# A change to a kernel

A Trainium2 kernel in raw Bass. Each change is traced through the code before it is run; then its result is given, and at the end why.

## The inputs

From the reference program:

~~~python
D_MODEL = 1024
BATCH = 1
SEQ = 256
DEPTH = 2
N_MIXERS = 2
HEAD_DIM = 64
N_HEADS = D_MODEL // HEAD_DIM
N_KV = 4
GQA = N_HEADS // N_KV
ROT_DIM = HEAD_DIM // 4
ROPE_THETA = 500000.0
NORM_EPS = 1e-6
Q_W = N_HEADS * HEAD_DIM
KV_W = N_KV * HEAD_DIM
CMP_LEN = 32
CMP_STRIDE = 16
CMP_HID = 4 * HEAD_DIM
SEL_BLOCK = 64
SEL_COUNT = 8
WINDOW = 256
NSA_Q_BLOCK = 32
NSA_IN = 2 * Q_W + 6 * KV_W + 3 * N_HEADS
MOBA_BLOCK = 256
MOBA_TOPK = 3
MOBA_Q_BLOCK = 8
MOBA_IN = 2 * Q_W + 2 * KV_W
N_A = (DEPTH + 1) // 2
N_B = DEPTH // 2
DEPTH_2 = 1
FFN_HIDDEN = 2816
FFN_RESIDUAL_WEIGHT = 0.5
MLA_HEADS = 8
MLA_NOPE_DIM = 64
MLA_ROPE_DIM = 32
MLA_V_DIM = 64
Q_LORA_RANK = 192
KV_LORA_RANK = 128
ROPE_THETA_2 = 10000.0
MAX_POS_OFFSET = 1024
FOX_HEADS = 8
FOX_HEAD_DIM = 64
FOX_WIDTH = FOX_HEADS * FOX_HEAD_DIM
FOX_BF_MIN = 1.0
FOX_BF_MAX = 6.0
MLA_WIDTH = MLA_HEADS * MLA_V_DIM
Q_BLOCK = 128
RMS_EPS = 1e-6
IN_WIDTH = sum(IN_SPLIT_SIZES)
_drawn_inputs = setup_inputs
def setup_inputs(seed=0):
    out = dict(first_inputs(seed))
    for name, value in second_inputs(seed + 1).items():
        if name != "x":
            out[name + "_2"] = value
    return out
def setup_inputs(seed=0):
    import zlib
    import numpy as np
    out = dict(_drawn_inputs(seed))
    spreads = {}
    factors = {'norm_g': 8.0,
     'ada_b': 5.153,
     'nsa_q_norm': 8.0,
     'nsa_k_norm': 8.0,
     'nsa_cmp_pe': 7.2,
     'nsa_cmp_b1': 8.0,
     'nsa_gate_b': 8.0,
     'moba_q_norm': 8.0,
     'moba_k_norm': 8.0,
     'ffn1_norm_2': 6.582,
     'mix_norm_2': 8.0,
     'mla_q_lat_norm_2': 8.0,
     'mla_kv_lat_norm_2': 22.754,
     'mla_q_nope_gain_2': 22.884,
     'mla_q_rope_gain_2': 27.446,
     'mla_k_nope_gain_2': 21.895,
     'mla_k_rope_gain_2': 32.736,
     'fox_q_gain_2': 8.0,
     'fox_k_gain_2': 8.0,
     'b_gate_2': 64.0,
     'ffn2_norm_2': 25.868}
    for name, (base, spread) in spreads.items():
        noise = np.random.default_rng([zlib.crc32(name.encode()), seed]).standard_normal(out[name].shape)
        drawn = base * np.exp(spread * noise) if base else spread * noise
        out[name] = __import__('jax').numpy.asarray(drawn.astype(out[name].dtype))
    for name, factor in factors.items():
        out[name] = (out[name] * factor).astype(out[name].dtype)
    return out
~~~

## The kernel

This version passes the check below. Parts that the changes do not touch are left out, as marked.

~~~python
import numpy as np
import concourse.bass as bass
from concourse import mybir
from concourse.alu_op_type import AluOpType as ALU
from contextlib import ExitStack
F32, F32R, I32 = mybir.dt.float32, mybir.dt.float32r, mybir.dt.int32
ACT = mybir.ActivationFunctionType
AX = mybir.AxisListType
P = 128
D = 1024
S = 256
TT = S // P
KT = D // P
HD = 64
# ... lines 15 to 21 left out
CJ = CMP_LEN // 2
MH, MN, MR = 8, 64, 32
MQ = MN + MR
# ... lines 25 to 32 left out
HALVES = (slice(0, 64), slice(64, 128))
# ... lines 34 to 44 left out
def unit_list():
# ... lines 46 to 52 left out
    heads = one("nsa_q0") + one("cmp_w1_0", CJ, 256, False) + one("nsa_q1")
# ... lines 54 to 68 left out
    units, at = [], 0
# ... lines 70 to 74 left out
    at, out = 0, {}
# ... lines 76 to 85 left out
ROT = 16
# ... lines 87 to 117 left out
    def at(self, key=0):
        return self.sem, self.values[key] if self.counted else 0
# ... lines 120 to 124 left out
    def wait_ge(self, sem, value):
        if self.met.get(sem.name, 0) < value:
            self.eng.wait_ge(sem, value)
            self.met[sem.name] = value
class Rehearsal:
    def then_inc(self, sem, by):
        return self
    def wait_ge(self, sem, value):
        return self
# ... lines 134 to 138 left out
def program(nc, wts, cols_d, rows_d, const_d, pos_d, gate_bias_d, x_d, out_d):
    units, _ = unit_list()
    of, size = {}, {}
    for u, (name, _, _, n, _, kt, _) in enumerate(units):
# ... lines 143 to 147 left out
    with ctx:
        def sb(name, shape, dt=F32, on=ctx):
            return on.enter_context(nc.sbuf_tensor(name, shape, dt))
        signals = []
        def signal(name, by=1):
            signals.append(Signal(ctx.enter_context(nc.semaphore(name)), by))
            return signals[-1]
# ... lines 155 to 186 left out
        def stat(n):
            used[0] += n
            assert used[0] <= 1012
            return stats[:, used[0] - n:used[0]]
# ... lines 191 to 195 left out
        mix = ExitStack()
# ... lines 197 to 225 left out
        tokq2 = sb("tok2_q", [P, TT, MH * MQ], on=mix2)
        tokk2 = sb("tok2_k", [P, TT, MH * MQ], on=mix2)
# ... lines 228 to 232 left out
        o2_hi, o2_lo = (sb(n, [P, KT, S], F32R, on=mix2) for n in ("o2_hi", "o2_lo"))
# ... lines 234 to 244 left out
        ffn2.close()
# ... lines 246 to 248 left out
        o_half = [banks[7][here, i * S:(i + 1) * S] for i, here in enumerate(HALVES)]
        fetched = [signal(f"w_raw{i}_in", 16) for i in range(NRAW)]
        eye_in, const_in, cols_in, pos_in, rows_in, x_in, bias0_in, bias1_in, out_stored = (
            signal(n, 16) for n in ("eye_in", "const_in", "cols_in", "pos_in", "rows_in", "x_in", "gate_bias0_in",
                                    "gate_bias1_in", "out_stored"))
        rounded, rested, streamed = (signal(n) for n in ("w_rounded", "w_rested", "w_streamed"))
        dve_step, act_step, pool_step = (signal(n) for n in ("dve_step", "act_step", "pool_step"))
        masks_done = signal("masks_done")
        filled, zeroed, cond_done, turns_reduced, cos_reduced, sin_done, cos_done, tables_done = (
            signal(n) for n in ("filled", "zeroed", "cond_done", "turns_reduced", "cos_reduced", "sin_done",
                                "cos_done", "tables_done"))
        ada_direct = signal("ada_direct")
# ... lines 261 to 267 stand in the diff
        hn_copied, hn_squared, hn_summed, hn_power, hn_scaled, hn_roped, heads_turned, heads_placed, mix_placed = (
            signal(n) for n in ("hn_copied", "hn_squared", "hn_summed", "hn_power", "hn_scaled", "hn_roped",
                                "heads_turned", "heads_placed", "mix_placed"))
        parity_even, parity_odd, tokens_paired, flat_done, cmp_used, gelu_done, cmp_down, kc_squared, kc_normed = (
            signal(n) for n in ("parity_even", "parity_odd", "tokens_paired", "flat_done", "cmp_used", "gelu_done",
                                "cmp_down", "kc_squared", "kc_normed"))
        kc_power, kc_doubled, kc_turned, kc_placed, vc_done, c_scored, c_masked, c_shifted, c_exped = (
            signal(n) for n in ("kc_power", "kc_doubled", "kc_turned", "kc_placed", "vc_done", "c_scored", "c_masked",
                                "c_shifted", "c_exped"))
        c_turned, pc_done, kc_rounded = signal("c_turned"), signal("pc_done"), signal("kc_rounded")
        gate_biased, gate_tanh, gates_turned, gates_done, z_tanh, z_done, v_done = (
            signal(n) for n in ("gate_biased", "gate_tanh", "gates_turned", "gates_done", "z_tanh", "z_done",
                                "v_done"))
        m_scored, m_reduced = signal("m_scored"), signal("m_reduced")
        scored, masked, shifted, exped, divided, p_turned, p_copied, valued = (
            signal(n) for n in ("scored", "masked", "shifted", "exped", "divided", "p_turned", "p_copied", "valued"))
        o_gated, o_rounded, o_rested, o_evicted, o_summed, o_turned, heads_rounded = (
            signal(n) for n in ("o_gated", "o_rounded", "o_rested", "o_evicted", "o_summed", "o_turned",
# ... lines 286 to 296 left out
        rs_headed, rs_rowed, g_scaled, fox_tail, g_tanh, mixed_fox, mixed_mla, mixed_sum, m_rounded, m_rested = (
            signal(n) for n in ("rs_headed", "rs_rowed", "g_scaled", "fox_tail", "g_tanh", "mixed_fox", "mixed_mla", "mixed_sum", "m_rounded", "m_rested"))
        heads = lambda z, tt, w: z[:, tt, 0:8 * w].rearrange("p (h d) -> p h d", d=w)
        kv = lambda tt, c0, n: tokk[:, tt, c0:c0 + n * HD].rearrange("p (h d) -> p h d", d=HD)
        qv = lambda j: lambda tt: tokq[:, tt, j * 512:(j + 1) * 512].rearrange("p (h d) -> p h d", d=HD)
        by_head = lambda z, d: z.rearrange("p (h d) -> p h d", d=d)
# ... lines 303 to 305 left out
        hn = {"nsa_kskw": head_norm(8, HD, 1, [(0, 4, turn_of["nsa_ks"], lambda tt: kv(tt, 0, 4)),
# ... lines 307 to 326 left out
        for s, per, branches, order in (("nsa", 2, slice(0, 2), (6, 2, 3, 4)), ("moba", 4, slice(0, 1), (6, 7, 4, 5))):
            nb = branches.stop
            for n in range(3 * NH // per):
# ... lines 330 to 332 left out
                fillings[s].append(dict(
                    t=t, bank=bank, all=banks[bank][:, :].rearrange("p (g n) -> p g n", n=wd), last=h0 + nh - 1,
                    mx=mx[:, t, h0:h0 + nh, :].rearrange("p h b -> p (h b)") if nb > 1 else mx[:, t, h0:h0 + nh, 0],
                    items=[(banks[bank][:, j * nb * wd:(j + 1) * nb * wd].rearrange("p (b n) -> p b n", b=nb),
                            qs[:, h, t * P:(t + 1) * P], kh[:, group(h), branches, 0:wd])
                           for j, h in enumerate(range(h0, h0 + nh))]))
        for i in range(8):
            h = i // 2 * 4 + i % 2
            slots["nsa"].append(dict(close=i // 2 if i % 2 else None, items=[
                dict(heads=(h, h + 2), keys=(group(h), br), mx=br, v=4 * br + group(h), part=1 + br) for br in range(2)]))
        for i in range(4):
            slots["moba"].append(dict(close=i, items=[
                dict(heads=(4 * i + e, 4 * i + 2 + e), keys=(group(4 * i + e), 0), mx=0, v=group(4 * i + e), part=e)
# ... lines 346 to 350 left out
            return [banks[b][:, 0:2 * n * (HD + 2)].rearrange("p (a b d) -> p a b d", a=2, b=n) for b in (7, 1)]
        def turned_items(e_):
            return (banks[4 + e_][:, :].rearrange("p (a s) -> p a s", a=2),
                    banks[6][:, e_ * S:(e_ + 1) * S].rearrange("p (a s) -> p a s", a=2))
        pair_factors = stat(4 * TT).rearrange("p (t a b) -> p t a b", t=TT, a=2)
        otok = tokq
        def head_items(w, scale, v0, kt0):
# ... lines 358 to 364 stand in the diff
        lat_ms, lat_rs = stat(TT * 3), stat(TT * 3)
        lat_v = (tmp[0], tmp[1], tmp[0])
        lat_cols = ((0, P, col("q_lat")[:, 0:1]), (P, QL - P, col("q_lat")[:, 1:2]), (QL, KVL, col("kv_lat")))
        def turned_tile(t, kp):
            return banks[((6, 7), (4, 5))[t][kp // 2]], kp % 2 * S
        direct = {0: (), 1: (3,), 2: (0,), 3: ()}
        last_row = {0: KT - 1, 1: KT - 3, 2: KT - 1, 3: KT - 1}
        def turned_x(i, kp):
            return banks[4 + (kp if i == 0 else kp % 3)]
        def tensor(e):
            w = Lane(e)
            def linear(name, pair, lhs, ready, tokens_out, free, k0=0, late=lambda k: [], between=None):
                hi, lo = lhs
                kts, n = size[name]
                pb, k = pairs[pair], 0
                for j, u in enumerate(of[name]):
# ... lines 381 to 389 left out
                    for t in range(TT if tokens_out else 0):
# ... lines 391 to 397 left out
                        mm.then_inc(*streamed((u, t)))
# ... lines 399 to 409 left out
                    if not tokens_out:
                        mm.then_inc(*streamed((u, 1)))
# ... lines 412 to 445 left out
            def norm_turns(i, free, kps=range(KT // 2)):
                for kp in kps:
                    b = turned_x(i, kp)
                    for t in range(TT):
                        w.wait_ge(*x_scaled.at((i, kp // 2, t)))
# ... lines 451 to 463 left out
            def q_turns(name, p2, bank, free):
# ... lines 465 to 468 left out
                turn(bank, [((pp * TT + tt) * P, tokq[:, tt, c0 + pp * P:c0 + (pp + 1) * P])
                            for pp in range(2) for tt in range(TT)]).then_inc(*heads_turned((name, p2)))
            def k_turns(name, br, bank, free):
                w.wait_ge(*hn_roped.at((name, 1, len(hn[name]["parts"]) - 1)))
                w.wait_ge(*hn_scaled.at((name, 1, len(hn[name]["parts"]) - 1)))
                w.wait_ge(*free)
                turn(bank, [((g2 * TT + tt) * P, tokk[:, tt, br * S + g2 * P:br * S + (g2 + 1) * P])
                            for g2 in range(2) for tt in range(TT)]).then_inc(*heads_turned((name, br)))
# ... lines 477 to 555 left out
            def pair_attention(s, v_ready, bank_free, hook):
# ... lines 557 to 576 left out
                for i in range(n + 3):
# ... lines 578 to 585 left out
                    pr = slots[s][i - 2]["close"] if 0 <= i - 2 < n else None
                    if pr is not None:
                        w.wait_ge(*(o_summed.at((s, i - 2)) if s == "nsa" else o_gated.at((s, pr))))
                        w.wait_ge(*bank_free[2](pr))
                        turn(banks[0], [((k * TT + tt) * P, otok[:, tt, (2 * pr + k) * P:(2 * pr + k + 1) * P])
                                        for k in range(2) for tt in range(TT)]).then_inc(*o_turned((s, pr)))
# ... lines 592 to 727 left out
            def tile_products(name, j, t, pair, lhs, ready, *free):
# ... lines 729 to 742 left out
                mm.then_inc(*streamed((u, t)))
            def tile_turns(t, free):
                for kp in range(KT // 2):
                    w.wait_ge(*x_scaled.at((1, kp // 2, t)))
# ... lines 747 to 821 left out
            def mix_turns(name, src, w_, h, bank, free):
                w.wait_ge(*free)
                turn(bank, [((j * TT + tt) * P, heads(src, tt, w_)[:, h + j, :])
                            for j in range(2) for tt in range(TT)]).then_inc(*heads_turned((name, h)))
# ... lines 826 to 852 left out
            for j in linear("fox_v", 1, (h_hi, h_lo), h_of(3), True, [hn_scaled.at(("fox_q", 1, 0))]):
                if j == 1:
                    fox_turns("fox_q", tokq2, 0, banks[6], lat_gained.at(0))
                    fox_turns("fox_q", tokq2, 2, banks[4], lat_gained.at(1))
                if j == 2:
                    fox_turns("fox_q", tokq2, 4, banks[5], lat_gained.at(2))
                    fox_turns("fox_q", tokq2, 6, banks[6], mix_placed.at(("fox_q", 0)))
            for i in range(4):
                b = (4, 5, 6, 4)[i]
                free = (mix_placed.at(("fox_q", 2)), mix_placed.at(("fox_q", 4)), mix_placed.at(("fox_q", 6)),
                        mix_placed.at(("fox_k", 0)))[i]
                fox_turns("fox_k", tokk2, 2 * i, banks[b], free)
            l_of = lambda k: [l_zeroed.at(1), l_rounded.at(k), l_rested.at(k)]
            whole(linear("mla_qn", 0, (l_hi, l_lo), l_of, True, [hn_scaled.at(("fox_k", 1, 0))]))
            whole(linear("mla_qr", 1, (l_hi, l_lo), l_of, True, [v_done.at(("fox", 1))]))
            whole(linear("mla_kn", 0, (l_hi, l_lo), l_of, True, [hn_copied.at(("mla_qn", 1))], k0=2))
# ... lines 869 to 875 stand in the diff
                for j in range(2):
                    yield from linear(f"br_fox{j}", j, (o2_hi, o2_lo), o_of("mix"), False, [g_scaled.at((2 + j, 1))],
                                      k0=4)
            gates_steps, fox_steps = gates_2(), branch_fox()
            def mla_turns(h, keys, free):
                if keys:
                    w.wait_ge(*hn_scaled.at(("mla_kn", 1, 0)))
                    w.wait_ge(*kr_spread.at(1))
                    mix_turns("mla_k", tokk2, MQ, h, banks[6], free)
                else:
                    for name in ("mla_qn", "mla_qr"):
                        w.wait_ge(*hn_scaled.at((name, 1, 0)))
                    w.wait_ge(*hn_roped.at(("mla_qr", 1, 0)))
                    mix_turns("mla_q", tokq2, MQ, h, banks[6], free)
            def mix_hook(i, step):
# ... lines 891 to 893 left out
                    next(gates_steps, None)
                if step == 2 and 5 <= i < 13:
                    mla_turns((i + 1) // 2 * 2 - 6, i % 2 == 0, p_copied.at(("mix", i - 4)))
                if step == 2 and 16 < i < 21:
                    next(fox_steps, None)
            attention("mix", mix_items, prob2_t,
                      lambda i: [mix_placed.at(("fox_q", 6)), mix_placed.at(("fox_k", 6))] if i < 8 else
# ... lines 901 to 907 stand in the diff
            for j in range(2):
                whole(linear(f"br_mla{j}", j, (o2_hi, o2_lo), o_of("mix"), False, [mixed_fox.at(2 * j + 1)]))
            residual("mix", ["mix_out0", "mix_out1"], 0, (h_hi, h_lo),
                     lambda k: [m_rounded.at(k // 2), m_rested.at(k // 2)],
                     [[mixed_mla.at(1)], [mixed_mla.at(3)]], 4, [masked.at(("mix", 14)), masked.at(("mix", 15))])
            feed_forward(2, 4, 0, "mix", [None, None, p_copied.at(("mix", 15))],
                         [[x_added.at(("mix", 0, 1))], [x_added.at(("mix", 1, 1))]], o_rested.at(("mix", 3)))
        def scalar(e):
            w = Lane(e)
            ahead = [0]
            def rounds(u, more=NSPLIT - 1):
                while ahead[0] <= min(u + more, len(units) - 1):
                    v = ahead[0]
                    ahead[0] += 1
                    if v in place:
                        i, c = place[v], units[v][2] * units[v][3]
                        w.wait_ge(*fetched[v % NRAW].at(v))
                        if i >= NSPLIT:
                            w.wait_ge(*streamed.at((split[i - NSPLIT], 1)))
                        e.activation(w_hi[i % NSPLIT][:, 0:c], raw[v % NRAW][:, 0:c],
                                     ACT.Copy).then_inc(*rounded(v))
            def copy(out, src, **more):
                return e.activation(out, src, ACT.Copy, **more)
# ... lines 931 to 936 left out
            def norm_scales(i, *after):
# ... lines 938 to 940 left out
                for j in range(2):
                    for t in range(TT):
                        half = slice(j * 512, (j + 1) * 512)
                        copy(scr[:, t, half], x[:, t, half], scale=norm_rs[i][:, t:t + 1]).then_inc(*x_scaled((i, j, t)))
# ... lines 945 to 961 left out
            def norm_rounds(i, kps=range(KT // 2), scale=None):
                for kp in kps:
                    k = 2 * kp
                    for kk in range(2):
                        w.wait_ge(*cols_in.at())
                        w.wait_ge(*x_turned.at((i, kp)))
                        copy(h_hi[:, k + kk, :], turned_x(i, kp)[:, kk * S:(kk + 1) * S],
                             scale=scale[:, k + kk:k + kk + 1]).then_inc(*h_rounded((i, k + kk)))
            def head_squares(name, *after):
                h = hn[name]
                d, c = h["dim"], h["heads"] * h["dim"]
                for at in after:
                    w.wait_ge(*at)
                for tt in range(TT):
                    w.wait_ge(*streamed.at((of[name][-1], tt)))
                    if name.startswith("fox"):
                        w.wait_ge(*rs_headed.at())
# ... lines 979 to 994 stand in the diff
                h = int(name[-1]) * 8 + 4 * p2
                w.wait_ge(*cols_in.at())
                w.wait_ge(*heads_turned.at((name, p2)))
                for i, here in enumerate(HALVES):
                    copy(qs[here, h:h + 4, :].rearrange("p (k i) s -> p i k s", i=2)[:, i, :, :],
                         bank[here, :].rearrange("p (k s) -> p k s", k=2),
                         scale=col(gain)[here, :]).then_inc(*heads_rounded((name, p2, i)))
            def k_places(name, gain, br, bank):
                w.wait_ge(*heads_turned.at((name, br)))
                for i, here in enumerate(HALVES):
                    for there in HALVES:
                        copy(kh[there, :, br, :].rearrange("p (k i) s -> p i k s", i=2)[:, i, :, :],
                             bank[here, :].rearrange("p (k s) -> p k s", k=2),
                             scale=col(gain)[here, :]).then_inc(*heads_rounded((name, br, i)))
            def scale_chunk(c, j):
                u = of[f"ada{c // 6}_{c % 6}"][j]
# ... lines 1011 to 1019 left out
            def z_half(name, pair, i):
                v = tmp[i]
                w.wait_ge(*streamed.at((of[name][-1], i if name.startswith("moba") else 1)))
                if i == 0:
                    w.wait_ge(*dve_free_tmp(name))
                e.activation(v[:, :], pairs[pair][i][:, :], ACT.Tanh, scale=0.5).then_inc(*z_tanh((name, i)))
# ... lines 1026 to 1028 left out
            def pair_attention(s, hook):
                n = len(slots[s])
                for i in range(n + 3):
# ... lines 1032 to 1041 left out
                    pr = slots[s][i - 2]["close"] if 0 <= i - 2 < n else None
                    if pr is not None:
                        w.wait_ge(*(o_gated if s == "nsa" else o_turned).at((s, pr)))
                        src = gated[:, :, :] if s == "nsa" else banks[0][:, :].rearrange("p (k s) -> p k s", k=2)
                        copy(o_hi[:, 2 * pr:2 * pr + 2, :], src).then_inc(*o_rounded((s, pr)))
                    hook(i, 1)
            def attention(s, items, sm, pt, hook):
# ... lines 1049 to 1059 stand in the diff
                        if j > 1:
                            w.wait_ge(*valued.at((s, j - 2)))
                        copy(pt[j % 2][:, :], banks[6][:, 0:3 * P]).then_inc(*p_copied((s, j)))
                    hook(i, 1)
                    if 0 <= i - 1 < n:
                        j = i - 1
                        m, it = sm[j % 4], items[j]
                        _, ng, su, _ = it["st"]
# ... lines 1068 to 1101 left out
            copy(mask_r[:, :], con("causal")[:, P:S]).then_inc(*masks_done())
            for tt in range(TT):
                w.wait_ge(*streamed.at((of["nsa_kcvc"][-1], tt)))
# ... lines 1105 to 1138 left out
            for j, u in enumerate(of["cmp_w1_1"]):
# ... lines 1140 to 1143 left out
                if j == 2:
                    w.wait_ge(*kc_turned.at())
                    copy(kc_hl[:, 0, :], banks[5][:, 0:P]).then_inc(*kc_rounded())
# ... lines 1147 to 1149 left out
            for j, u in enumerate(of["nsa_vsvw"]):
                rounds(u)
                if j == 1:
                    w.wait_ge(*cmp_down.at(1))
                    w.wait_ge(*zeroed.at(2))
                    for g in range(NKV):
                        gs = slice(g * CPAD, (g + 1) * CPAD)
                        copy(vc[gs, g, :], banks[6][gs, 0:HD]).then_inc(*vc_done(g))
# ... lines 1158 to 1162 left out
            for tt in range(TT):
                w.wait_ge(*streamed.at((of["nsa_vsvw"][-1], tt)))
                copy(tokv[:, tt, :, 0:HD], by_head(pairs[1][tt][:, :], HD)).then_inc(*v_done(("nsa", tt)))
# ... lines 1166 to 1170 left out
            def compressed_weights(tt):
                w.wait_ge(*c_shifted.at(tt))
                dst = scr[:, tt, 512:1024].rearrange("p (r g a n) -> p g r a n", r=4, g=2, a=2)
# ... lines 1174 to 1205 left out
            def tile_scales(t):
                w.wait_ge(*norm_power.at((1, t)))
                w.wait_ge(*c_turned.at(1))
                for j in range(2):
                    half = slice(j * 512, (j + 1) * 512)
                    copy(scr[:, t, half], x[:, t, half], scale=norm_rs[1][:, t:t + 1]).then_inc(*x_scaled((1, j, t)))
            def tile_round(t, kp):
                k, here = 2 * kp, slice(t * P, (t + 1) * P)
# ... lines 1214 to 1245 left out
            for tt in range(TT):
                w.wait_ge(*streamed.at((of["moba_kv"][-1], tt)))
                copy(tokv[:, tt, 0:NKV, 0:HD], by_head(pairs[1][tt][:, S:2 * S], HD)).then_inc(*v_done(("moba", tt)))
# ... lines 1249 to 1279 left out
            def feed_forward(f, i, p0):
                a_hi, _ = ffn_a[f]
# ... lines 1282 to 1285 left out
                def act_rounds(n):
                    w.wait_ge(*act_done.at((f, n)))
                    copy(a_hi[:, 2 * n:2 * n + 2, :], ffn_v[f][n % 2][:, :, :]).then_inc(*a_rounded((f, n)))
# ... lines 1289 to 1307 left out
            for tt in range(TT):
                w.wait_ge(*streamed.at((of["mix_lat"][-1], tt)))
                w.wait_ge(*norm_power.at(3))
                copy(lat[:, tt, :], pairs[0][tt][:, 0:LAT], scale=norm_rs[3][:, tt:tt + 1]).then_inc(*lat_in(tt))
# ... lines 1312 to 1326 left out
            for j, u in enumerate(of["fox_k"]):
                rounds(u)
                if j == 2:
                    for i, (_, n, _) in enumerate(lat_cols):
                        w.wait_ge(*lat_gained.at(i))
                        w.wait_ge(*l_zeroed.at(1))
                        copy(l_hi[0:n, i, :], lat_v[i][0:n, 0:S]).then_inc(*l_rounded(i))
            head_squares("fox_k", hn_summed.at(("fox_q", 1)))
            def mix_places(name, dst, w_, h, bank, gain, *after):
                for at in after:
                    w.wait_ge(*at)
                w.wait_ge(*heads_turned.at((name, h)))
                w.wait_ge(*tables_done.at(1))
                copy(dst[0:w_, h:h + 2, :].rearrange("p k t -> p (k t)"), bank[0:w_, :],
                     scale=gain[0:w_, :]).then_inc(*mix_placed((name, h)))
            for j, u in enumerate(of["fox_v"]):
                rounds(u)
                if j == 2:
                    mix_places("fox_q", q2_t, FK, 0, banks[6], fox_q_gain)
                    mix_places("fox_q", q2_t, FK, 2, banks[4], fox_q_gain)
                if j == 3:
                    mix_places("fox_q", q2_t, FK, 4, banks[5], fox_q_gain)
                    mix_places("fox_q", q2_t, FK, 6, banks[6], fox_q_gain)
            for tt in range(TT):
                w.wait_ge(*streamed.at((of["fox_v"][-1], tt)))
                copy(tokv2[:, tt, 512:1024], pairs[1][tt][:, :],
                     scale=norm_rs[3][:, tt:tt + 1]).then_inc(*v_done(("fox", tt)))
# ... lines 1354 to 1370 stand in the diff
            def gate_tanhs(j):
                w.wait_ge(*half_b_done.at())
                for k in range(4 * j, 4 * j + 4):
                    w.wait_ge(*g_scaled.at((j, k % 4 // 2)))
                    e.activation(gate2[:, k, :], gate2[:, k, :], ACT.Tanh, bias=half_b[:, k:k + 1],
                                 scale=0.5).then_inc(*g_tanh(k))
            def mix_hook(i, step):
                if step == 0 and 6 <= i < 14:
                    h = i // 2 * 2 - 6
                    if i % 2:
# ... lines 1381 to 1387 stand in the diff
                    gate_tanhs(i // 4 - 1)
                if step == 2 and 16 < i < 21:
                    rounds(fox_units[i - 17])
            attention("mix", mix_items, soft2, prob2_t, mix_hook)
            rounds(of["br_mla1"][1], 0)
            for j in range(2):
                for i in range(2):
                    k = 4 * j + 2 * i
                    v = tmp[i][:, :].rearrange("p (k s) -> p k s", k=2)
                    if i == 0:
                        rounds(of["mix_out0"][2 * j], 0)
                    w.wait_ge(*mixed_sum.at(k // 2))
                    copy(h_hi[:, k:k + 2, :], v, scale=0.5).then_inc(*m_rounded(k // 2))
            residual("mix", ["mix_out0", "mix_out1"], 4, hn_summed.at(("mla_kn", 1)), col("ffn2"))
            feed_forward(2, 4, 0)
        def vector(e):
            w = Lane(e)
            ahead = [0]
            def rests(u, more=NSPLIT - 2):
                while ahead[0] <= min(u + more, len(units) - 1):
                    v = ahead[0]
                    ahead[0] += 1
                    if v in place:
                        i, c = place[v], units[v][2] * units[v][3]
                        w.wait_ge(*rounded.at(v))
                        e.tensor_tensor(w_lo[i % NSPLIT][:, 0:c], raw[v % NRAW][:, 0:c],
                                        w_hi[i % NSPLIT][:, 0:c].bitcast(F32), ALU.subtract).then_inc(*rested(v))
# ... lines 1415 to 1433 left out
            def spread_rests(*kps):
                for kp in kps:
                    w.wait_ge(*h_rounded.at((0, 2 * kp + 1)))
                    w.wait_ge(*spread.at((0, kp)))
                    e.tensor_tensor(h_lo[:, 2 * kp:2 * kp + 2, :], tmp[kp % 2][:, :].rearrange("p (k t) -> p k t", k=2),
                                    h_hi[:, 2 * kp:2 * kp + 2, :].bitcast(F32),
                                    ALU.subtract).then_inc(*h_rested((0, 2 * kp), (0, 2 * kp + 1)))
            def norm_rests(i, gain, ks=range(KT)):
                for k in ks:
                    b = banks[4 + k // 2 % 3][:, (k % 2) * S:(k % 2 + 1) * S]
                    w.wait_ge(*h_rounded.at((i, k | 1)))
                    e.scalar_tensor_tensor(h_lo[:, k, :], b, gain[:, k:k + 1], h_hi[:, k, :].bitcast(F32), ALU.mult,
                                           ALU.subtract).then_inc(*h_rested((i, k)))
            def head_sums(name):
                h = hn[name]
                for tt in range(TT):
                    w.wait_ge(*hn_squared.at((name, tt)))
                    e.reduce_sum(h["ms"][:, tt * h["heads"]:(tt + 1) * h["heads"]],
                                 by_head(squares[:, tt, 0:h["heads"] * h["dim"]], h["dim"]),
                                 AX.X).then_inc(*hn_summed((name, tt)))
# ... lines 1454 to 1503 left out
            def z_products(name, j, pair, i):
                k = j * 4 + 2 * i
                dst = zs[:, k:k + 2, :].rearrange("p k t -> p (k t)")
                if name.startswith("moba"):
                    dst = z_tok[:, i, j * 512:(j + 1) * 512]
                w.wait_ge(*z_tanh.at((name, i)))
                e.scalar_tensor_tensor(dst, tmp[i][:, :], 1.0,
                                       pairs[pair][i][:, :], ALU.add, ALU.mult).then_inc(*z_done((name, i)))
            def residual(s, names, p0, scale, *after, norm=None):
                for at in after:
                    w.wait_ge(*at)
                for j, name in enumerate(names):
# ... lines 1516 to 1519 left out
                    for tt in range(TT):
                        o, b = x[:, tt, j * 512:(j + 1) * 512], pairs[p0[j]][tt]
                        w.wait_ge(*streamed.at((of[name][-1], tt)))
# ... lines 1523 to 1537 left out
            def pair_attention(s, hook):
# ... lines 1539 to 1572 left out
                for i in range(n + 3):
                    pr = slots[s][i - 2]["close"] if 0 <= i - 2 < n else None
# ... lines 1575 to 1583 left out
                    if pr is not None and s == "nsa":
                        w.wait_ge(*o_turned.at((s, pr)))
                        if pr:
                            w.wait_ge(*o_rested.at((s, pr - 1)))
                        e.scalar_tensor_tensor(gated[:, :, :], banks[0][:, :].rearrange("p (k s) -> p k s", k=2), 0.5,
                                               zs[:, 2 * pr:2 * pr + 2, :], ALU.mult, ALU.mult).then_inc(*o_gated((s, pr)))
                    hook(i, 0)
                    if pr is not None:
                        w.wait_ge(*o_rounded.at((s, pr)))
                        src = gated[:, :, :] if s == "nsa" else banks[0][:, :].rearrange("p (k s) -> p k s", k=2)
                        e.tensor_tensor(o_lo[:, 2 * pr:2 * pr + 2, :], src,
                                        o_hi[:, 2 * pr:2 * pr + 2, :].bitcast(F32), ALU.subtract).then_inc(*o_rested((s, pr)))
                    hook(i, 1)
            def attention(s, items, sm, hook):
# ... lines 1598 to 1609 stand in the diff
                        mx, ng, _, _ = it["st"]
                        w.wait_ge(*scored.at((s, j)))
                        if j > 3:
                            w.wait_ge(*p_turned.at((s, j - 4)))
                        step(e.tensor_tensor_reduce(m[:, 0:P], bank[:, 0:P], mask[:, P:S], 1.0, -3e38, ALU.add,
                                                    ALU.max, mx[:, 0:1]))
                        e.tensor_tensor_reduce(m[:, P:3 * P], bank[:, P:3 * P], mask, 1.0, -3e38, ALU.add, ALU.max,
                                               mx[:, 1:2]).then_inc(*masked((s, j)))
                    if 0 <= i - 2 < n:
                        _, _, su, rc = items[i - 2]["st"]
# ... lines 1620 to 1633 left out
            def q_rests(name, gain, p2, bank):
                h = int(name[-1]) * 8 + 4 * p2
                for i, here in enumerate(HALVES):
# ... lines 1637 to 1639 left out
                    e.scalar_tensor_tensor(lo, bank[here, :].rearrange("p (k s) -> p k s", k=2), col(gain)[here, :],
                                           hi.bitcast(F32), ALU.mult, ALU.subtract).then_inc(*heads_placed((name, p2)))
            def k_rests(name, gain, br, bank):
                for i, here in enumerate(HALVES):
# ... lines 1644 to 1646 left out
                    e.scalar_tensor_tensor(lo, bank[here, :].rearrange("p (k s) -> p k s", k=2), col(gain)[here, :],
                                           hi.bitcast(F32), ALU.mult, ALU.subtract).then_inc(*heads_placed((name, br)))
# ... lines 1649 to 1672 left out
            def rotation_tables():
# ... lines 1674 to 1692 left out
                e.tensor_tensor(fox_q_gain, col("fox_q"), con("fox_scale"), ALU.mult).then_inc(*tables_done(1))
# ... lines 1694 to 1718 left out
            for tt in range(TT):
                w.wait_ge(*streamed.at((of["nsa_kcvc"][-1], tt)))
# ... lines 1721 to 1758 left out
            for j, u in enumerate(of["cmp_w1_1"]):
                rests(u)
                if j == 0:
                    head_sums("nsa_q1")
                    w.wait_ge(*streamed.at((of["nsa_gate"][-1], 1)))
# ... lines 1764 to 1772 left out
            e.tensor_tensor(kc_hl[:, 1, :], banks[5][:, 0:P], kc_hl[:, 0, :].bitcast(F32),
                            ALU.subtract).then_inc(*kc_placed())
# ... lines 1775 to 1784 left out
            def compressed_shift(tt):
# ... lines 1786 to 1806 left out
                e.tensor_tensor(sv, sv, bcast(c_mx[tt].unsqueeze(2), [P, NH, CPAD]),
                                ALU.subtract).then_inc(*c_shifted(tt))
# ... lines 1809 to 1859 left out
            def half_gated(j, tt):
                w.wait_ge(*streamed.at((of[f"nsa_out{j}"][-1], tt)))
# ... lines 1862 to 1885 left out
            def tile_rest(t, kp):
                k, here = 2 * kp, slice(t * P, (t + 1) * P)
                w.wait_ge(*h_rounded.at((1, k, t)))
                e.tensor_tensor(h_lo[:, k:k + 2, here], tmp[t][:, kp % 2 * S:(kp % 2 + 1) * S].rearrange(
                    "p (k t) -> p k t", k=2), h_hi[:, k:k + 2, here].bitcast(F32),
                                ALU.subtract).then_inc(*h_rested((1, k, t), (1, k + 1, t)))
# ... lines 1892 to 1971 left out
            def feed_forward(f, i, p0):
                a_hi, a_lo = ffn_a[f]
                def scaled(n):
                    banks_, row_ = pairs[(p0 + n) % 2], bcast(rs_row[i][:, :].unsqueeze(1), [P, 2, S])
                    w.wait_ge(*streamed.at((of[f"ffn{f}_up{n}"][-1], 1)))
# ... lines 1977 to 1987 left out
                def act_rests(n):
                    w.wait_ge(*a_rounded.at((f, n)))
                    e.tensor_tensor(a_lo[:, 2 * n:2 * n + 2, :], ffn_v[f][n % 2][:, :, :],
                                    a_hi[:, 2 * n:2 * n + 2, :].bitcast(F32), ALU.subtract).then_inc(*a_rested((f, n)))
# ... lines 1992 to 2014 left out
            w.wait_ge(*streamed.at((of["ffn1_down1"][-1], 1)))
# ... lines 2016 to 2024 left out
            for j, u in enumerate(of["fox_q"]):
# ... lines 2026 to 2035 left out
                if j == 2:
                    w.wait_ge(*f_logged.at())
                    e.scalar_tensor_tensor(f, f, 0.0, s1, ALU.min, ALU.subtract).then_inc(*f_done())
# ... lines 2039 to 2044 left out
            for j, u in enumerate(of["fox_k"]):
# ... lines 2046 to 2052 left out
                if j == 2:
                    def rest(i):
                        n = lat_cols[i][1]
                        w.wait_ge(*l_rounded.at(i))
                        e.scalar_tensor_tensor(l_lo[0:n, i, :], lat_v[i][0:n, 0:S], 1.0, l_hi[0:n, i, :].bitcast(F32),
                                               ALU.mult, ALU.subtract).then_inc(*l_rested(i))
# ... lines 2059 to 2069 left out
                if j == 3:
                    head_scales("fox_q")
            for j, u in enumerate(of["fox_v"]):
                rests(u)
                if j == 0:
                    head_sums("fox_k")
                if j == 3:
# ... lines 2077 to 2086 stand in the diff
            def fox_mixes(j):
                for i in range(2):
                    k = 4 * j + 2 * i
                    w.wait_ge(*streamed.at((of[f"br_fox{j}"][-1], 1)))
                    w.wait_ge(*g_tanh.at(8 + k + 1))
                    w.wait_ge(*kr_spread.at(1))
                    e.scalar_tensor_tensor(mixed[:, k:k + 2, :], gate2[:, 8 + k:10 + k, :], 1.0,
                                           pairs[j][i][:, :].rearrange("p (k s) -> p k s", k=2), ALU.add,
                                           ALU.mult).then_inc(*mixed_fox(2 * j + i))
            def gate_scales(j):
                for i in range(2):
                    k = 4 * j + 2 * i
                    w.wait_ge(*streamed.at((gate_units[4 * j + 3], 1)))
                    w.wait_ge(*rs_rowed.at())
                    e.tensor_tensor(gate2[:, k:k + 2, :], pairs[j % 2][i][:, :].rearrange("p (k s) -> p k s", k=2),
                                    bcast(rs_row[3][:, :].unsqueeze(1), [P, 2, S]), ALU.mult).then_inc(*g_scaled((j, i)))
# ... lines 2103 to 2114 left out
            def split_sums(j):
                for i in range(2):
# ... lines 2117 to 2119 left out
                    e.scalar_tensor_tensor(h_lo[:, k:k + 2, :], v, 0.5, h_hi[:, k:k + 2, :].bitcast(F32), ALU.mult,
                                           ALU.subtract).then_inc(*m_rested(k // 2))
            for j in range(2):
# ... lines 2123 to 2127 left out
                for i in range(2):
                    k = 4 * j + 2 * i
                    w.wait_ge(*streamed.at((of[f"br_mla{j}"][-1], 1)))
# ... lines 2131 to 2144 left out
        def gpsimd(e):
# ... lines 2146 to 2150 left out
            def rope(v, cs, sn, n, dim, done, key, *after):
                half = dim // 2
# ... lines 2153 to 2227 left out
            w.wait_ge(*streamed.at((of["ffn1_down1"][-1], 1)))
# ... lines 2229 to 2238 left out
            def fox_tails(name, src, one, sums):
                for tt in range(TT):
                    v, cu = heads(src, tt, FK), decay[:, 2, tt, :].unsqueeze(2)
                    w.wait_ge(*sums_done.at())
                    w.wait_ge(*streamed.at((of["ffn1_down1"][-1], 1)))
# ... lines 2244 to 2256 left out
            for tt in range(TT):
                k1 = lat[:, tt, QL + KVL:QL + KVL + MR].unsqueeze(1)
                w.wait_ge(*kr_done.at(tt))
                w.wait_ge(*heads_turned.at(("fox_k", 6)))
                e.tensor_copy(heads(tokk2, tt, MQ)[:, :, MN:MQ],
                              bcast(k1, [P, MH, MR])).then_inc(*kr_spread(tt))
            head_ropes("mla_qr")
            norm(4)
        def sync(e):
            w = Lane(e)
            def fetch(u):
                _, _, m, n, _, _, at = units[u]
# ... lines 2269 to 2302 left out
            for j in range(2):
                for tt in range(TT):
                    half = slice(j * 512, (j + 1) * 512)
                    w.wait_ge(*x_added.at(("ffn2", j, tt)))
                    e.dma_start(rows_of[:, tt, half], x[:, tt, half]).then_inc(*out_stored((j, tt)))
            w.wait_ge(*out_stored.at((1, 1)))
        for engine in (tensor, scalar, vector, gpsimd, sync):
# ... lines 2310 to 2369 left out
    for name, k, m, n, _, _, at in units:
# ... lines 2371 to 2373 left out
def packed_columns(a):
# ... lines 2375 to 2394 left out
    pair = lambda gain: column(ones(ROT), gain[ROT:], ones(ROT), gain[ROT:])
# ... lines 2396 to 2416 left out
    at = np.arange(NKV)[:, None] * CPAD + np.arange(NCMP)[None, :]
# ... lines 2418 to 2434 left out
~~~

## The check

Each version is built for the chip and then run in the instruction-level simulator with its race detector on. The run must end, and the outputs must be finite and agree with the reference within bounds. A version can fail by a data race, a semaphore race, a deadlock, NaN or inf, wrong values, a read of memory that it has not written, or a refusal by the build. The simulator fills memory that was never written with NaN and refuses most reads of bytes that still belong to an earlier tile.

## Change 1, to the kernel above

~~~diff
--- before.py
+++ after.py
@@ -261,7 +261,7 @@
         ada_scaled, ada_summed, ada_mac, ada_turned, ada_cols, ada_done, gate_row_done = (
             signal(n) for n in ("ada_scaled", "ada_summed", "ada_mac", "ada_turned", "ada_cols", "ada_done",
                                 "gate_row_done"))
-        x_scaled = signal("x_scaled")
+        x_scaled, keys_copied = signal("x_scaled"), signal("keys_copied")
         squared, norm_mean, norm_power, diag_done, x_turned, modulated, spread, h_rounded, h_rested = (
             signal(n) for n in ("squared", "norm_mean", "norm_power", "diag_done", "x_turned", "modulated",
                                 "h_spread", "h_rounded", "h_rested"))
@@ -358,7 +358,7 @@
             return [dict(q=lambda t, h=h: q2_t[0:w, h, t * P:(t + 1) * P], k=lambda n, h=h: k2_t[0:w, h, 0:n],
                          v=lambda j, h=h: tokv2[:, j, v0 + h // 2 * P:v0 + (h // 2 + 1) * P], scale=scale,
                          out=o_acc[:, (h % 2) * S:(h % 2 + 1) * S],
-                         close=kt0 + h // 2 if h % 2 else None, st=[stat(TT) for _ in range(4)])
+                         pair=kt0 + h // 2, half=h % 2, st=[stat(TT) for _ in range(4)])
                     for h in range(8)]
         mix_items = head_items(FK, 1.0, 512, 4) + head_items(MQ, MQ ** -0.5, 0, 0)
         parts = ((0, QL), (QL, KVL), (QL + KVL, MR))
@@ -869,7 +869,7 @@
             whole(linear("mla_v", 1, (l_hi, l_lo), l_of, True, [hn_copied.at(("mla_qr", 1))], k0=2))
             def gates_2():
                 for j, name in enumerate(("gate_mla0", "gate_mla1", "gate_fox0", "gate_fox1")):
-                    free = ([hn_copied.at(("mla_kn", 1))], [v_done.at(("mla", 1))], [g_scaled.at((0, 1))],
+                    free = ([keys_copied.at(("mla_kn", 1))], [v_done.at(("mla", 1))], [g_scaled.at((0, 1))],
                             [g_scaled.at((1, 1))])[j]
                     yield from linear(name, j % 2, (h_hi, h_lo), h_of(3), False, free)
             def branch_fox():
@@ -901,7 +901,7 @@
                       [mix_placed.at(("mla_k", (i - 8) // 2 * 2))],
                       lambda j: [v_done.at(("fox" if j < 8 else "mla", 1))],
                       [mix_placed.at(("fox_k", 6)), mix_placed.at(("fox_k", 2)), mix_placed.at(("fox_k", 4))],
-                      lambda j: o_rested.at(("mix", 4 + j // 2 - 1 if j < 10 else j // 2 - 5)) if j > 1 else
+                      lambda j: o_rested.at(("head", j - 2)) if j > 1 else
                       o_evicted.at(("moba", 3)), mix_hook)
             whole(gates_steps)
             whole(fox_steps)
@@ -979,16 +979,23 @@
                     e.activation(by_head(squares[:, tt, 0:c], d), by_head(h["pair"][tt][:, 0:c], d), ACT.Square,
                                  scale=rs_head[:, tt:tt + 1] if name.startswith("fox") else
                                  d ** -0.5).then_inc(*hn_squared((name, tt)))
-            def head_copies(name, dst, *after):
+            def head_copies(name, *after):
                 h = hn[name]
+                (_, _, _, dst), = h["parts"]
                 d, c = h["dim"], h["heads"] * h["dim"]
                 for at in after:
                     w.wait_ge(*at)
                 for tt in range(TT):
                     w.wait_ge(*streamed.at((of[name][-1], tt)))
                     copy(dst(tt), by_head(h["pair"][tt][:, 0:c], d)).then_inc(*hn_copied((name, tt)))
+            def copied_squares(name, *after):
+                h = hn[name]
+                (_, _, _, dst), = h["parts"]
+                d, c = h["dim"], h["heads"] * h["dim"]
+                for at in after:
+                    w.wait_ge(*at)
                 for tt in range(TT):
-                    w.wait_ge(*hn_copied.at((name, tt)))
+                    w.wait_ge(*(keys_copied if name == "mla_kn" else hn_copied).at((name, tt)))
                     e.activation(by_head(squares[:, tt, 0:c], d), dst(tt), ACT.Square,
                                  scale=d ** -0.5).then_inc(*hn_squared((name, tt)))
             def q_places(name, gain, p2, bank):
@@ -1049,11 +1056,10 @@
                 n = len(items)
                 for i in range(n + 6):
                     hook(i, 0)
-                    if 0 <= i - 6 < n and items[i - 6]["close"] is not None:
-                        pr = items[i - 6]["close"]
+                    if 0 <= i - 6 < n:
+                        pr, here, o = items[i - 6]["pair"], HALVES[items[i - 6]["half"]], o_half[items[i - 6]["half"]]
                         w.wait_ge(*valued.at((s, i - 6)))
-                        for here, o in zip(HALVES, o_half):
-                            copy(o2_hi[here, pr, :], o).then_inc(*o_rounded((s, pr)))
+                        copy(o2_hi[here, pr, :], o).then_inc(*o_rounded((s, pr), ("head", i - 6)))
                     if 0 <= i - 4 < n:
                         j = i - 4
                         w.wait_ge(*p_turned.at((s, j)))
@@ -1354,17 +1360,17 @@
             for i in range(4):
                 mix_places("fox_k", k2_t, FK, 2 * i, banks[(4, 5, 6, 4)[i]], col("fox_k"))
             rounds(of["mla_qn"][0])
-            head_copies("mla_qn", lambda tt: heads(tokq2, tt, MQ)[:, :, 0:MN], hn_summed.at(("fox_k", 1)),
-                        heads_turned.at(("fox_q", 6)))
+            head_copies("mla_qn", heads_turned.at(("fox_q", 6)))
+            head_copies("mla_qr")
+            copied_squares("mla_qn", hn_summed.at(("fox_k", 1)))
             rounds(of["mla_qr"][0])
-            head_copies("mla_qr", lambda tt: heads(tokq2, tt, MQ)[:, :, MN:MQ], hn_summed.at(("mla_qn", 1)))
             rounds(of["mla_kn"][0])
-            head_copies("mla_kn", lambda tt: heads(tokk2, tt, MQ)[:, :, 0:MN], hn_summed.at(("mla_qr", 1)),
-                        heads_turned.at(("fox_k", 6)))
-            rounds(of["mla_v"][0])
             for tt in range(TT):
                 w.wait_ge(*streamed.at((of["mla_v"][-1], tt)))
                 copy(tokv2[:, tt, 0:512], pairs[1][tt][:, :]).then_inc(*v_done(("mla", tt)))
+            copied_squares("mla_qr", hn_summed.at(("mla_qn", 1)))
+            rounds(of["mla_v"][0])
+            copied_squares("mla_kn", hn_summed.at(("mla_qr", 1)))
             gate_names = ("gate_mla0", "gate_mla1", "gate_fox0", "gate_fox1")
             gate_units = [(j, n, u) for j, name in enumerate(gate_names) for n, u in enumerate(of[name])]
             fox_units = [u for j in range(2) for u in of[f"br_fox{j}"]]
@@ -1381,7 +1387,7 @@
                         mix_places("mla_k", k2_t, MQ, h, banks[6], col("mla_k"))
                     else:
                         mix_places("mla_q", q2_t, MQ, h, banks[6], col("mla_q"), scored.at(("mix", h + 1)))
-                if step == 2 and i < 16:
+                if step == (1 if i > 3 else 2) and i < 16:
                     j, n, u = gate_units[i]
                     rounds(u)
                 if step == 2 and i in (4, 8, 12, 16):
@@ -1598,12 +1604,11 @@
                 n, mask = len(items), con("causal")
                 w.wait_ge(*const_in.at())
                 for i in range(n + 6):
-                    pr = items[i - 6]["close"] if 0 <= i - 6 < n else None
-                    if pr is not None:
-                        w.wait_ge(*o_rounded.at((s, pr)))
-                        for here, o in zip(HALVES, o_half):
-                            e.tensor_tensor(o2_lo[here, pr, :], o, o2_hi[here, pr, :].bitcast(F32),
-                                            ALU.subtract).then_inc(*o_rested((s, pr)))
+                    if 0 <= i - 6 < n:
+                        pr, here, o = items[i - 6]["pair"], HALVES[items[i - 6]["half"]], o_half[items[i - 6]["half"]]
+                        w.wait_ge(*o_rounded.at(("head", i - 6)))
+                        e.tensor_tensor(o2_lo[here, pr, :], o, o2_hi[here, pr, :].bitcast(F32),
+                                        ALU.subtract).then_inc(*o_rested((s, pr), ("head", i - 6)))
                     if 0 <= i - 1 < n:
                         j = i - 1
                         it, bank, m = items[j], banks[4 + j % 2], sm[j % 4]
@@ -2077,10 +2082,15 @@
                     head_scales("fox_k")
             rests(of["mla_qn"][0])
             rests(of["mla_qr"][0])
+            w.wait_ge(*heads_turned.at(("fox_k", 6)))
+            for tt in range(TT):
+                w.wait_ge(*streamed.at((of["mla_kn"][-1], tt)))
+                e.tensor_copy(heads(tokk2, tt, MQ)[:, :, 0:MN],
+                              by_head(hn["mla_kn"]["pair"][tt][:, 0:MH * MN], MN)).then_inc(*keys_copied(("mla_kn", tt)))
+            rests(of["mla_kn"][0])
             head_sums("mla_qn")
-            rests(of["mla_kn"][0])
+            rests(of["mla_v"][0])
             head_sums("mla_qr")
-            rests(of["mla_v"][0])
             head_sums("mla_kn")
             gate_units = [u for name in ("gate_mla0", "gate_mla1", "gate_fox0", "gate_fox1") for u in of[name]]
             fox_units = [u for j in range(2) for u in of[f"br_fox{j}"]]
~~~

### Trace

1. The hunks, in order.
- A new semaphore `keys_copied`.
- `head_items`: `close` becomes `pair=kt0 + h // 2, half=h % 2`.
- `gates_2`: the first gate on pair 0 is freed by `keys_copied` (mla_kn, 1).
- Tensor attention: the accumulator wait becomes `o_rested.at(("head", j - 2))`.
- `head_copies` is split; `copied_squares` reads the SBUF copy and writes `squares`.
- Scalar attention: one half of bank 7 is copied to `o2_hi` per head, under two keys.
- Scalar order: qn and qr copies, qn squares, `mla_v` copies, qr squares, kn squares.
- Scalar `mix_hook`: rounds move to step 1 for i > 3.
- Vector attention: one half of `o2_lo` per head.
- Vector: copies mla_kn from pair 0 to `tokk2`, then rests and sums reordered.

2. `keys_copied`. VectorE increments it at tt 0 and 1, giving values 1 and 2. Readers are `gates_2` (key 1) and the kn squares. No wait on `hn_copied` for `mla_kn` remains in the printed lines. The copy reads PSUM and writes SBUF in fp32, which VectorE may do. It waits for `heads_turned` (fox_k, 6), the last fox read of `tokk2`, and for `streamed` of the last kn unit per tile. GpSimd's `kr_spread` writes columns MN:MQ, while this copy writes 0:MN, so their bytes are disjoint.

3. Pair reuse. mla_qn and mla_kn use pair 0; kn waits for `hn_copied` (mla_qn, 1). mla_qr and mla_v use pair 1; v waits for `hn_copied` (mla_qr, 1). The old squares already read `dst(tt)`, so they do not hold PSUM. Gate 0 on pair 0 waits for the vector copy, and gate 1 on pair 1 for `v_done`. These accumulators are all released by a completed reader.

4. `squares` and `tokq2`. Could a squares write overtake a sum? qn squares wait for `hn_summed` (fox_k, 1), qr squares for qn sums, kn squares for qr sums. The qr copies carry no wait on `tokq2` themselves, but the same queue has already waited for `heads_turned` (fox_q, 6) in the qn copies. Their columns differ from the qn columns. Both buffers are covered.

5. Could the new order deadlock? VectorE waits for `streamed` mla_kn before summing qn. TensorE needs for it the qn copies and the kn weights: `rests(of["mla_qr"][0])` looks ahead by `NSPLIT - 2`, and scalar `rounds(of["mla_qr"][0])` by `NSPLIT - 1`. The value of NSPLIT and the unit counts are left out. If each of these products is one unit and NSPLIT is 3, kn is rested by the qr call, and v by the kn call before `head_sums("mla_qn")`. ScalarE waits for `streamed` mla_v, which needs `hn_copied` (mla_qr, 1), issued earlier. Nothing printed closes a cycle.

6. Hook move. At scalar i = 4, `rounds(gate unit 4)` runs before exp of item 3. It may wait for `streamed` of an earlier split unit, consumed by the tensor hooks at earlier iterations. Those do not need exp 3 as far as printed: the tensor turn in iteration i is of item i-4, since `mla_turns` there frees bank 6 by `p_copied.at(("mix", i - 4))`. No cycle shows.

7. Keys and counts. Each head increments `o_rounded` and `o_rested` once, with both ("mix", pair) and ("head", j). Multiple keys on one increment already exist in `h_rested((0, 2 * kp), (0, 2 * kp + 1))`. The pair key is named twice; the storage of `values` is left out. If the later value stands, `o_of("mix")` waits for the odd head, as needed.

8. Bank 7 before the change. `o_half` is `banks[7][here, i * S:(i + 1) * S]`: both halves lie in one 2 KiB bank, columns 0:256 and 256:512. Heads 0 and 1 were both valued before ScalarE read anything, and head 2 waited for `o_rested` of the pair. TensorE writes and readers of the bank were therefore disjoint in time.

9. Bank 7 after it. Head j's value waits for ("head", j-2) only. Head 0: ScalarE waits `valued` (mix, 0) and reads partitions 0:64, columns 0:256, at its iteration 6. Head 1 (j = 1) waits for `o_evicted` (moba, 3) and `v_done` (fox, 1), plus its own `p_copied` (mix, 1). Its lhs is `tokv2` with 128 columns, so its output spans partitions 0:128, including the quadrants being read, at columns 256:512 of the same bank. The definition of `o_acc` is left out, but `o_half` reads its result from bank 7.

10. Does another wait order the two? `p_copied(1)` is issued at scalar iteration 5, ahead of the head 0 copy at iteration 6. `p_copied(2)` is behind that copy, but head 1 does not need it for its data. If TensorE values item i-5 in iteration i, its turn there is of item i-4 = 2, which needs bank 6 free through `p_copied(1)`; that wait gives no order, though `mla_turns` in the same iteration waits for `p_copied(2)` and so orders ScalarE's read, not VectorE's. The exact value offset is in left-out lines.

11. Middle trip: head 8 waits for ("head", 6) and `p_copied(8)`, issued at scalar iteration 12; the copy of head 7 comes at iteration 13. It may still be reading partitions 64:128. Last trip: head 15 waits for ("head", 13) and `p_copied(15)`, scalar iteration 19; the copy of head 14 is at iteration 20. No turn of a seventeenth item exists, so even a later tensor offset gives no turn-based order here. VectorE's subtraction of head 14 also reads bank 7 and is not waited for either. The fox hooks wait on weights rounded with lookahead, which the printed lines do not tie to these reads.

12. Is this a fault, the bytes being disjoint? The Trainium skill's PSUM page states that two engines on the same bank and quadrant at once collide, disjoint columns included, reads and writes alike, and that the guard must be by bank and quadrant. The kernel's own `norm_rests` waits for `h_rounded.at((i, k | 1))`, both halves of a bank, before reading either. ScalarE reading head j+1 beside VectorE on head j uses opposite partition halves, which is harmless. The TensorE write against either reader is not.

13. `has_written` bits. The first matmul of head j+1 may clear the bank's bits, but head j has finished accumulating, and clearing bits leaves data. Values would stay right apart from the collision.

14. Weighing. The SBUF moves, pair reuse and sums are closed by their waits. The remaining fault is the alternate-half scheme in one bank: write of head j+1 against the VectorE read of head j, unordered from the first heads to the last, and from head 7 on against the ScalarE read too. The forecast is a data race of the PSUM bank kind; doubt remains over the left-out attention lines and whether execution actually overlaps.

Verdict before the run: it fails with a data race (chance of passing: 30 in 100).

### Result

The version failed with a data race.

~~~text
PsumBankConflict: PSUM bank conflict (core 0): PE WRITE(bank7) and the earlier DVE READ(bank7) both use PSUM bank 7, partitions 0-31, and nothing orders them: the earlier instruction is DVE instruction #674 and engine PE is only synchronized with DVE instructions through #670.
Prior Instruction I-9403 : DVE TensorTensor wait:S[o_rounded]>=9 out=[dt.float32r@o2_lo_set+1024:[[2048, 64], [1, 256]]] in=[dt.float32@bank7_set:[[512, 64], [1, 256]], dt.float32@o2_hi_set+1024:[[2048, 64], [1, 256]]] op=AluOpType.subtract  update:S[o_rested]++1
Current Instruction I-4279 :  PE Matmult out=[dt.float32@bank7_set+256:[[512, 128], [1, 256]]] in=[dt.float32@prob2_t1_set:[[384, 128], [1, 256]], dt.float32@tok2_v_set+512:[[2048, 128], [1, 128]]] start_tensor_calc=True stop_tensor_calc=False tile_size=(128, 128) tile_position=(0, 0) 
~~~

## Trying a fix

Step 9 found it. PE's "bank7_set+256" write is head 1's first product; DVE #674, `o_lo_set`-style subtraction into `o2_lo_set+1024`, is head 0's read on partitions 0:64. PE's synchronization ends at DVE #670. A repair must make every head after the first wait for ("head", j - 1).

~~~diff
--- before.py
+++ after.py
@@ -902,5 +902,5 @@
                       lambda j: [v_done.at(("fox" if j < 8 else "mla", 1))],
                       [mix_placed.at(("fox_k", 6)), mix_placed.at(("fox_k", 2)), mix_placed.at(("fox_k", 4))],
-                      lambda j: o_rested.at(("head", j - 2)) if j > 1 else
+                      lambda j: o_rested.at(("head", j - 1)) if j > 0 else
                       o_evicted.at(("moba", 3)), mix_hook)
             whole(gates_steps)
~~~

VectorE's subtraction follows ScalarE's copy of the same head, so its increment frees bank 7 from both readers before TensorE writes the next head. Even heads already had this distance in the passing version. Odd heads now wait likewise, which could close a cycle through the hooks or left-out attention lines; the printed iteration offsets are the same for both parities and show none. Key storage and faults hidden behind the first message leave some doubt. Chance of passing: 80 in 100.

The patched version passed the check.

The pass confirms that waiting for `("head", j - 1)` orders each head's product after both readers of bank 7 and closes no cycle; the patched version was not run on a chip. It cures the fault and keeps per-head eviction, but gives up the overlap of a product with the previous head's reads. "`o_lo_set`-style" names nothing in the message: DVE reads `bank7_set` and `o2_hi_set`. "Must" is too strong: a separate bank per half, if one were free, would also meet the rule, and so would reading both halves only after the pair is valued, as before the change.

## Why change 1 failed

The guard has to be by bank and quadrant. The Trainium skill's PSUM page gives the rule: TensorE and VectorE on one bank and quadrant at once collide, even at disjoint columns. Before the change, both heads of a pair were valued before either half was read, and the next even head waited for `o_rested` of the whole pair. By that page a chip raises `PSUM_COLLISION` and readers mostly get wrong data whenever the two overlap in time; this is not run here.

The trace in hindsight. The forecast was right. Steps 9 and 12 decided it. Step 11 named the VectorE subtraction, the kind of reader reported, for head 14. Step 5 rested on a supposed NSPLIT of 3, steps 6 and 10 on left-out attention lines, and step 9 on the unprinted `o_acc`. The message settles that `o_acc` lies in bank 7 and that no hidden wait orders the reported pair. The patched version keeps the SBUF copies, the reordered sums, the rounds at step 1 and the two keys on one increment, and it passes; so the doubts of steps 5, 6 and 7 came to nothing in this check, though NSPLIT and the storage of `values` remain unprinted.

To carry over. When a PSUM buffer's release is split from a pair to single halves, check that everything the next matmul writes lies in other banks or quadrants than what is still being read. Here the two halves that are read lie in different quadrants, but each product covers all 128 partitions. Disjoint columns of one bank and quadrant still need the next matmul ordered after every reader there.
